# A change to a kernel

A Trainium2 kernel in raw Bass. Each change is traced through the code before it is run; then its result is given, and at the end why.

## The inputs

From the reference program:

~~~python
D_MODEL = 1024
BATCH = 1
SEQ = 1024
DEPTH = 1
N_MIXERS = 3
RMS_EPS = 1e-6
BLOCK = 128
NEG = -1e30
SWA_HEAD_DIM = 64
SWA_HEADS = D_MODEL // SWA_HEAD_DIM
SWA_KV_HEADS = SWA_HEADS // 8
SWA_GROUP = SWA_HEADS // SWA_KV_HEADS
WINDOW = 128
SB_HEAD_DIM = 64
SB_HEADS = D_MODEL // SB_HEAD_DIM
RET_QK_DIM = 256
RET_HEADS = D_MODEL // RET_QK_DIM
RET_V_DIM = 2 * RET_QK_DIM
D_FF = 4 * D_MODEL
N_A = len(range(0, DEPTH, N_MIXERS))
N_B = len(range(1, DEPTH, N_MIXERS))
N_C = len(range(2, DEPTH, N_MIXERS))
GRID_W = 64
CTX_LEN = 256
MLA_HEADS = 8
QK_NOPE = 64
QK_ROPE = 32
QK_DIM = QK_NOPE + QK_ROPE
V_DIM = 64
Q_LORA = 384
KV_LORA = 256
ROPE_THETA = 10000.0
Q_BLOCK = 128
F_GROUPS = 4
F_GROUP_DIM = 128
D_F = F_GROUPS * F_GROUP_DIM
OFF_Q = 0
OFF_KV = OFF_Q + Q_LORA
OFF_KPE = OFF_KV + KV_LORA
OFF_F = OFF_KPE + QK_ROPE
OFF_GA = OFF_F + D_F
OFF_GB = OFF_GA + D_MODEL
N_IN = OFF_GB + D_MODEL
N_EXPERTS = 16
D_EXPERT = 512
CAPACITY_FACTOR = 2
EPS = 1e-6
def setup_inputs(seed=0):
    out = dict(first_inputs(seed))
    for name, value in second_inputs(seed + 1).items():
        if name != "x":
            out[name + "_2"] = value
    return out
def setup_inputs(seed=0):
    import zlib
    import numpy as np
    out = dict(_drawn_inputs(seed))
    spreads = {}
    factors = {'attn_norm': 5.4,
     'mlp_norm': 3.021,
     'final_norm': 2.885,
     'swa_sinks': 2.858,
     'ctx_2': 8.0,
     'c_ctx_2': 8.0,
     'b_mod_2': 4.457,
     'norm1_g_2': 8.0,
     'q_a_norm_g_2': 8.0,
     'kv_a_norm_g_2': 8.0,
     'w_q_up_2': 4.603,
     'q_norm_g_2': 8.0,
     'k_norm_g_2': 8.0,
     'norm2_g_2': 8.0}
    for name, (base, spread) in spreads.items():
        noise = np.random.default_rng([zlib.crc32(name.encode()), seed]).standard_normal(out[name].shape)
        drawn = base * np.exp(spread * noise) if base else spread * noise
        out[name] = __import__('jax').numpy.asarray(drawn.astype(out[name].dtype))
    for name, factor in factors.items():
        out[name] = (out[name] * factor).astype(out[name].dtype)
    return out
~~~

## The kernel

This version passes the check below. Parts that the changes do not touch are left out, as marked.

~~~python
from contextlib import ExitStack
import numpy as np
import concourse.bass as bass
from concourse import mybir
F32 = mybir.dt.float32
F32R = mybir.dt.float32r
U32 = mybir.dt.uint32
ALU = mybir.AluOpType
ACT = mybir.ActivationFunctionType
AX = mybir.AxisListType
P = 128
T = 1024
# ... lines 13 to 15 left out
KB = 1024
MLA_SCALE = 96.0 ** -0.5
O_CONST = 0
O_RING = 7 * KB
N_RAW, N_HL = 3, 4
O_HL = O_RING + N_RAW * 4 * KB
O_X = O_HL + N_HL * 8 * KB
O_U = O_X + 32 * KB
O_V = O_U + 64 * KB
ARENA = O_V + 60 * KB
class Eng:
    def __init__(self, e):
        self.e, self.met = e, {}
    def wait_ge(self, sem, value):
        if self.met.get(id(sem), 0) < value:
# ... lines 31 to 34 left out
        self.sem, self.value, self.taken = sem, {}, 0
# ... lines 36 to 47 left out
class Loads:
    def __init__(self, sem):
        self.sem = sem
    def at(self, n):
        return self.sem, 16 * n
class Stage:
    def __init__(self, sem, name, pool=True):
        self.pe, self.act, self.dve = (Steps(sem(f"{name}_{e}")) for e in ("products", "act", "dve"))
        self.pool = Steps(sem(f"{name}_pool")) if pool else None
def build(nc, A, out):
    ctx = ExitStack()
    with ctx:
        _program(nc, A, out, ctx)
# ... lines 61 to 66 left out
def _program(nc, A, out, ctx):
    def sem(name):
        return ctx.enter_context(nc.semaphore(name))
    base = (nc.sbuf_base + 31) // 32 * 32
    ctx.enter_context(nc.sbuf_tensor("arena", [P, ARENA // 4], F32))
    psum = ctx.enter_context(nc.psum_tensor("psum", [P, 8, 512], F32))
    def at(name, shape, off, dt=F32):
        return nc.alloc_sbuf_tensor_at(name, [P] + list(shape), dt, offset=base + off)
    def pair(name, shape, off_hi, off_lo):
        return at(name + "_hi", shape, off_hi, F32R), at(name + "_lo", shape, off_lo, F32R)
    def bank(b, lo=0, hi=512):
        return psum[:, b, lo:hi]
    def two(b, c0=0, c1=1024):
        return psum[:, b:b + 2, :].rearrange("p b n -> p (b n)")[:, c0:c1]
    def half(i):
        return slice(512 * i, 512 * i + 512)
    ident = at("ident", [128], O_CONST)
    ones = at("ones", [128], O_CONST + 512)
    vec = at("vec", [128], O_CONST + 1024)
    mod = at("mod", [64], O_CONST + 1536)
    gq = at("gq", [32], O_CONST + 2048)
    gk = at("gk", [32], O_CONST + 2048 + 128)
    rope = at("rope", [8, 64], O_CONST + 3072)
    small = at("small", [128], O_CONST + 5120)
    st = at("st", [4, 16], O_CONST + 5632)
    modb = at("modb", [64], O_CONST + 5888)
    G1, G2, GF = vec[:, 0:8], vec[:, 8:16], vec[:, 16:24]
    N1, N2 = vec[:, 24:32], vec[:, 32:40]
    GQA, GKVA = vec[:, 40:43], vec[:, 43:45]
    BMOD = vec[:, 48:96]
    SINK = vec[:, 96:112]
    EPSV = vec[:, 112:113]
    INV1024, INV384, INV256 = vec[:, 113:114], vec[:, 114:115], vec[:, 115:116]
    INV_EPS, EPSEPS = vec[:, 117:119], vec[:, 119:120]
    GQD, GKD, GQK = vec[:, 124:125], vec[:, 125:126], vec[:, 126:127]
    consts, vec_in = Loads(sem("consts_in")), Loads(sem("vec_in"))
    def ident_rows(n):
        return ident[:, None, :].to_broadcast([P, n, P])
    def by_block(v, n):
        return v.unsqueeze(2).to_broadcast([P, n, P])
    turn = [0]
    def next_banks(n=1, but=()):
        b = turn[0]
        while b + n > 8 or set(but) & set(range(b, b + n)):
            b = (b + 1) % 8
        turn[0] = (b + n) % 8
        return b
    emptied = {}
    def claim(pe, b, n=1):
        for i in range(b, b + n):
            for mark in emptied.pop(i, ()):
                pe.wait_ge(*mark)
    def hand_over(b, n, *marks):
        for i in range(b, b + n):
            emptied[i] = marks
# ... lines 122 to 127 stand in the diff
    w_hl = [pair(f"w{i}", [1024], O_HL + i * 8 * KB, O_HL + i * 8 * KB + 4 * KB) for i in range(N_HL)]
    w_raw_free = [None] * N_RAW
    w_hi, w_lo = sem("w_hi_made"), sem("w_lo_made")
# ... lines 131 to 156 stand in the diff
        return src.rearrange("p (k c) -> p k c", c=x.side), both[:, :, 0, :], both[:, :, 1, :]
    def make_hi(act, upto):
        while made["hi"] <= min(upto, len(tiles) - 1):
            x = tiles[made["hi"]]
            act.wait_ge(*w_in[x.slot].at(x.load))
            if x.place_before is not None:
                act.wait_ge(*tiles[x.place_before].done)
            for mark in resume_at.get(made["hi"], ()):
                act.wait_ge(*mark)
            src, hi, _ = parts_of(x)
            act.e.activation(hi, src, ACT.Copy).then_inc(w_hi, 1)
            made["hi"] += 1
    def make_lo(dve, upto):
        while made["lo"] <= min(upto, len(tiles) - 1):
            x = tiles[made["lo"]]
            dve.wait_ge(w_hi, made["lo"] + 1)
            src, hi, lo = parts_of(x)
            dve.e.tensor_tensor(lo, src, f(hi), ALU.subtract).then_inc(w_lo, 1)
            made["lo"] += 1
    def use(pe, t):
        pe.wait_ge(w_lo, t + 1)
        return w_hl[tiles[t].place]
    def cols(w, k, n):
        return w[0][:, k * n:(k + 1) * n], w[1][:, k * n:(k + 1) * n]
    def ch(t, k, c0=0, c1=1024):
        return t[0][:, k, c0:c1], t[1][:, k, c0:c1]
    class Norm:
        def __init__(self, name, sg, n, sq, inv, width=T, slot=0, but=(), scale=None, col=0):
            self.name, self.s, self.n, self.sq, self.inv, self.w, self.slot = name, sg, n, sq, inv, width, slot
            self.nb, self.scale = width // P, scale
            self.col = slice(col, col + self.nb)
            self.banks = (self.nb + 3) // 4
            self.b_sum = next_banks(1, but)
            self.b = None
        def plan_banks(self, but=()):
            self.b = next_banks(self.banks, but)
        def buf(self, k):
            return self.sq[1 + k % (len(self.sq) - 1) if k else 0][:, 0:self.w]
        def square(self, act, k, x, *marks):
            for mark in marks:
                act.wait_ge(*mark)
            before = k - (len(self.sq) - 1)
            if before > 0:
                act.wait_ge(*self.s.dve(self.name, "add", before))
# ... lines 201 to 217 left out
        def root(self, act, *marks):
# ... lines 219 to 221 left out
            act.e.activation(st[:, self.slot, self.col], psum[:, self.b_sum, 0:self.nb], ACT.Sqrt,
                             bias=EPSV).then_inc(*self.s.act.one(self.name, "sd"))
        def diag(self, dve, dg, *marks):
            r = st[:, self.slot + 1, self.col]
            dve.wait_ge(*self.s.act(self.name, "sd"))
            dve.e.reciprocal(r, st[:, self.slot, self.col]).then_inc(*self.s.dve.one(self.name, "rs"))
# ... lines 228 to 250 left out
    class NormH(Norm):
        def __init__(self, name, sg, n, sq, inv, warm=None, **other):
            super().__init__(name, sg, n, sq, inv, **other)
            self.b_sums, self.warm_at = (self.b_sum, next_banks(1, other.get("but", ()))), warm
# ... lines 255 to 289 left out
        def root(self, act, i):
            act.wait_ge(*self.s.pe(self.name, "sum", i))
            act.e.activation(st[:, self.slot, 4 * i:4 * i + 4], psum[:, self.b_sums[i], 0:4], ACT.Sqrt,
                             bias=EPSV).then_inc(*self.s.act.one(self.name, "sd", i))
        def diag(self, dve, dg, i):
            r = st[:, self.slot + 1, 4 * i:4 * i + 4]
            dve.wait_ge(*self.s.act(self.name, "sd", i))
            dve.e.reciprocal(r, st[:, self.slot, 4 * i:4 * i + 4]).then_inc(*self.s.dve.one(self.name, "rs", i))
# ... lines 298 to 329 left out
    X = at("X", [8, 1024], O_X)
    x_in = [Loads(sem(f"x_in{i}")) for i in range(8)]
# ... lines 332 to 337 left out
    R = [at(f"R{i}", [1024], O_X + (18 + 4 * i) * KB) for i in range(2)]
    RX = at("RX", [1024], O_RING + 8 * KB)
# ... lines 340 to 356 left out
    def in_sp(sp):
        sp.e.dma_start(vec[:], A["vec"]).then_inc(vec_in.sem, 16)
        load_tile(sp, T_K)
        for k in range(8):
            sp.e.dma_start(X[:, k, :], A["xT"][:, k, :]).then_inc(x_in[k].sem, 16)
            if k == 0:
                load_tile(sp, T_V)
    def in_pool(pool):
        for dst, src in ((ident, "ident"), (ones, "ones"), (gq, "gq"), (gk, "gk"), (rope, "rope")):
            pool.e.dma_start(dst[:], A[src]).then_inc(consts.sem, 16)
    def in_act(act):
        make_hi(act, T_K)
        act.wait_ge(*vec_in.at(1))
        for k in range(8):
            if k == 1:
                make_hi(act, T_V)
# ... lines 373 to 380 left out
        make_hi(act, T_V + 1)
        for i in range(2):
            nm1.root(act, i)
    def in_dve(dve):
        make_lo(dve, T_K)
        dve.wait_ge(*vec_in.at(1))
        for k in range(8):
            if k == 1:
                make_lo(dve, T_V)
# ... lines 390 to 398 left out
        make_lo(dve, T_V + 1)
# ... lines 400 to 433 left out
    EX = [at(f"EX{z}", [8, 2, 256], O_X + 16 * z * KB) for z in range(2)]
    qr = at("qr", [2, 8, 2, 256], O_X)[:, :, 0, :, 0:128]
# ... lines 436 to 444 left out
    B_T, B_O = (0, 1), (kv_b[2], kv_b[3])
    bias_in = [Loads(sem(f"bias_in{i}")) for i in range(2)]
    spill_out = [Loads(sem(f"os_out{i}")) for i in range(2)]
    spill_in = [Loads(sem(f"os_in{i}")) for i in range(2)]
# ... lines 449 to 457 left out
    T_Q = [tile("w_q", j, ("q", j)) for j in range(8)]
# ... lines 459 to 524 left out
    for j in range(8):
        tiles[T_Q[j]].done = sw.pe("q", j, 1)
    w_raw_free[2] = [sw.dve("qr", 7, 1)]
# ... lines 528 to 535 left out
    def v_blocks(i, x):
        src = bank(B_T[i]).rearrange("p (n h d) -> p n h d", n=4, h=2)
        return src, vz[x][:, 4 * i:4 * i + 4, :].rearrange("p n (a d) -> p n a d", d=64)[:, :, 0:3:2, :]
    def turned(j, kb, ap):
        return ap.rearrange("p (h q) -> p h q", h=2)[:, :, 0:256 if kb < 7 else 128]
    def swa_pool(pool):
        for z in range(2):
            pool.wait_ge(*si.pe("n1", "sum", 1))
            pool.e.dma_start(bS[z][:], A["bias"][z]).then_inc(bias_in[z].sem, 16)
        for j in range(-1, 6):
# ... lines 546 to 551 left out
            if j + 3 < 8:
                pool.wait_ge(*sw.dve("max", j + 1, 7, 1))
                pool.e.dma_start(bS[(j + 3) % 2][:], A["bias"][j + 3]).then_inc(bias_in[(j + 3) % 2].sem, 16)
# ... lines 555 to 564 left out
    def spill(pool, j, i):
        for x, o in enumerate((Ohi, Olo)):
            pool.e.dma_start(A["os"][x, j, :, half(i)].bitcast(F32R), o[:, half(i)]).then_inc(spill_out[i].sem, 16)
    def reload(pool, j):
        for x in range(2):
            pool.e.dma_start(O1[x][:, j, :], A["os"][x, j].bitcast(F32R)).then_inc(spill_in[j // 5].sem, 16)
    def swa_act(act):
# ... lines 572 to 593 left out
        make_hi(act, T_Q[1])
# ... lines 595 to 597 left out
        for j in range(-1, 9):
            for s in range(8):
                now, nxt, far = 0 <= j < 8, j + 1 < 8, j + 2 < 8
                if s == 2 and j < 0:
                    for i in range(2):
                        src, d = v_blocks(i, 0)
                        act.wait_ge(*sw.pe("vt", i))
                        act.wait_ge(*sw.dve("vz0", 0))
                        act.e.activation(d, src, ACT.Copy).then_inc(*sw.act.one("vh", i))
# ... lines 607 to 643 left out
                if s == 5 and j + 3 < 8:
                    make_hi(act, T_Q[j + 3])
                if s == 5 and j in (5, 6):
                    make_hi(act, T_Q[7] + j - 4)
# ... lines 648 to 655 left out
    def swa_dve(dve):
# ... lines 657 to 691 left out
        make_lo(dve, T_Q[1])
        queries(0, 1)
        for j in range(-1, 9):
            for s in range(8):
                now, nxt, far = 0 <= j < 8, j + 1 < 8, j + 2 < 8
                if s == 3 and j < 0:
                    for i in range(2):
                        dve.wait_ge(*sw.act("vh", i))
                        dve.wait_ge(*sw.dve("vz0", 1))
                        src, d0 = v_blocks(i, 0)
                        dve.e.tensor_tensor(v_blocks(i, 1)[1], src, f(d0), ALU.subtract).then_inc(*sw.dve.one("vl", i))
# ... lines 703 to 763 left out
                if s == 7 and j + 3 < 8:
                    make_lo(dve, T_Q[j + 3])
                if s == 7 and j in (5, 6):
                    make_lo(dve, T_Q[7] + j - 4)
    def swa_pe(pe):
        def queries(j, i, ks):
            w = use(pe, T_Q[j])
# ... lines 771 to 863 left out
    xr_in = [Loads(sem(f"xr_in{i}")) for i in range(4)]
# ... lines 865 to 883 left out
    def so_pool(pool):
        for i in range(4):
            pool.wait_ge(*sw.pe("turn", 6 + i // 2, 7))
            pool.e.dma_start(X[:, 2 * i:2 * i + 2, :], A["xT"][:, 2 * i:2 * i + 2, :]).then_inc(xr_in[i].sem, 16)
# ... lines 888 to 903 left out
    def so_act(act):
# ... lines 905 to 907 left out
        for n in range(8):
            make_hi(act, T_SO[n] + 3)
# ... lines 910 to 921 left out
    def so_dve(dve):
# ... lines 923 to 926 left out
        for n in range(8):
            make_lo(dve, T_SO[n] + 3)
# ... lines 929 to 948 left out
    mraw_in = [Loads(sem(f"mraw_in{i}")) for i in range(2)]
    srow_in = Loads(sem("srow_in"))
    ml = Stage(sem, "mlp", pool=False)
    mlp = [("up", i) for i in range(6)]
    for g in range(8):
        mlp.append(("down", g))
# ... lines 955 to 1005 left out
    def row_load(pool, who):
# ... lines 1007 to 1010 left out
        pool.e.dma_start(srow[:], A[("c_b", "cc_b")[who]]).then_inc(srow_in.sem, 16)
    def mod_load(pool, n):
        if n < 128:
# ... lines 1014 to 1017 left out
            pool.e.dma_start(mraw[n % 2][:], A["w_mod"][mod_jobs[n][1]]).then_inc(mraw_in[n % 2].sem, 16)
# ... lines 1019 to 1038 left out
    def mlp_act(act):
        silu_row(act, 0)
        for what, i in mlp:
            if what == "up":
                make_hi(act, T_UP[i] + 3)
# ... lines 1044 to 1049 left out
            else:
                for n in range(8):
                    if n % 2 == 0:
                        make_hi(act, T_DN[i, n // 2] + 3)
# ... lines 1054 to 1073 left out
    def mlp_dve(dve):
        for what, i in mlp:
            if what == "up":
                make_lo(dve, T_UP[i] + 3)
# ... lines 1078 to 1090 left out
                    dve.e.tensor_tensor(lo, r, f(hi), ALU.subtract).then_inc(*ml.dve.one("lo", i, h))
            else:
                for n in range(8):
                    if n % 2 == 0:
                        make_lo(dve, T_DN[i, n // 2] + 3)
# ... lines 1096 to 1157 left out
    x1_out = [Loads(sem(f"x1_out{i}")) for i in range(4)]
    r1_out = Loads(sem("r1_out"))
# ... lines 1160 to 1219 left out
    def final_dve(dve):
        e = dve.e
        def t(k, x, *step):
            e.scalar_tensor_tensor(tmp[k % 2][:, x], X[:, k, x], SCF[:, k:k + 1], two(f_rb)[:, x], ALU.mult,
# ... lines 1224 to 1261 left out
    Y = pair("Y", [4, 1024], O_X, O_X + 16 * KB)
    cd_in = Loads(sem("cd_in"))
# ... lines 1264 to 1275 left out
    def four_pool(pool):
        for k in range(8):
            pool.wait_ge(*ml.dve("x", 7, k, 1))
            pool.e.dma_start(A["x1s"][:, k, :], X[:, k, :]).then_inc(x1_out[k // 2].sem, 16)
        pool.wait_ge(*fn.pe("sums", 1))
        pool.e.dma_start(cdr[:], A["dft_c"]).then_inc(cd_in.sem, 16)
        pool.wait_ge(*fn.dve("r1"))
        pool.e.dma_start(A["r1s"].rearrange("a (b p) -> p (a b)", p=P), r1, allow_slow_non_contiguous=True).then_inc(r1_out.sem, 16)
# ... lines 1284 to 1294 left out
    def four_act(act):
# ... lines 1296 to 1314 left out
        def z(g):
# ... lines 1316 to 1318 left out
            act.e.activation(Z[g % 2][0][:], two(g_b[g]), ACT.Copy).then_inc(*fo.act.one("z", g))
# ... lines 1320 to 1332 left out
        make_hi(act, T_F[3])
# ... lines 1334 to 1337 left out
        make_hi(act, T_DFT[1])
# ... lines 1339 to 1344 left out
        make_hi(act, T_DFT[1] + 1)
# ... lines 1346 to 1356 left out
        make_hi(act, T_DFT[1] + 2)
# ... lines 1358 to 1360 left out
    def four_dve(dve):
# ... lines 1362 to 1387 left out
        def z_lo(g):
            dve.wait_ge(*fo.act("z", g))
            e.tensor_tensor(Z[g % 2][1][:], two(g_b[g]), f(Z[g % 2][0][:]), ALU.subtract).then_inc(
# ... lines 1391 to 1410 left out
        make_lo(dve, T_F[3])
# ... lines 1412 to 1420 left out
        make_lo(dve, T_DFT[1])
# ... lines 1422 to 1430 left out
        make_lo(dve, T_DFT[1] + 1)
# ... lines 1432 to 1434 left out
        make_lo(dve, T_DFT[1] + 2)
# ... lines 1436 to 1499 left out
    ctx_in = Loads(sem("ctx_in"))
    ts_out = [Loads(sem(f"ts_out{i}")) for i in range(2)]
# ... lines 1502 to 1504 left out
    nc_ = Norm("nc", gb, 8, csq, INV1024, width=TC)
    for j in range(8):
# ... lines 1507 to 1529 left out
        T_GB.append(tile("w_gb", j, gb.pe("gb", j, 1)))
        T_FO.append(tile("w_fo", j, gb.pe("fo", j, 1), 512))
    def hc(k):
        return HC[:, k, :], HCl[k // 4][:, k % 4, :]
    def gates_b_pool(pool):
        pool.e.dma_start(cT[:], A["ctxT"]).then_inc(ctx_in.sem, 16)
        for j in range(8):
            pool.wait_ge(*gb.dve("fo", j, 1))
            pool.e.dma_start(A["ts"][j], tsb[j % 2][:]).then_inc(ts_out[j % 2].sem, 16)
    def gates_b_act(act):
        for j in range(8):
# ... lines 1541 to 1543 left out
            make_hi(act, T_GB[j] + 3)
# ... lines 1545 to 1552 left out
            make_hi(act, T_FO[j] + 3)
# ... lines 1554 to 1558 left out
    def gates_b_dve(dve):
        for j in range(8):
# ... lines 1561 to 1563 left out
            make_lo(dve, T_FO[j] + 3)
# ... lines 1565 to 1609 left out
    qs = [at(f"qs{i}", [1024], O_X + 4 * i * KB) for i in range(2)]
    ks = [at(f"ks{i}", [TA], O_X + (8 + 5 * i) * KB) for i in range(2)]
    ss, kss, qeps, rk, rk2 = (small[:, a:b] for a, b in ((0, 80), (80, 90), (90, 98), (98, 108), (108, 118)))
    kpT = at("kpT", [TA], O_X + 18 * KB)
    kpe = at("kpe", [10, 32], O_X + 30 * KB)
    twice = at("twice", [32], O_CONST + 2304)
    gas = [at(f"gas{i}", [1024], O_V + 4 * i * KB) for i in range(2)]
    ga_out = [Loads(sem(f"ga_out{i}")) for i in range(2)]
# ... lines 1618 to 1621 left out
    for k in range(3):
# ... lines 1623 to 1629 left out
        T_QA.append(tile("w_qa", k, la.pe("q", k, 1)))
    for k in range(2):
# ... lines 1632 to 1636 left out
        T_KVA.append(tile("w_kva", k, la.pe("k", k, 2)))
# ... lines 1638 to 1649 left out
    def plan_ga(j):
# ... lines 1651 to 1654 left out
        T_GA.append(tile("w_ga", j, la.pe("ga", j, 1)))
    def ga_act(act, j):
        make_hi(act, min(T_GA[j] + 3, T_VUP))
# ... lines 1658 to 1664 left out
        act.e.dma_start(A["gas"][j], gas[s][:]).then_inc(ga_out[s].sem, 16)
# ... lines 1666 to 1724 left out
    def latent_act(act):
        act.wait_ge(*gb.dve("fo", 7, 1))
        for k in range(3):
            make_hi(act, T_QA[k] + 3)
# ... lines 1729 to 1739 left out
        for k in range(2):
            make_hi(act, T_KVA[k] + 3)
# ... lines 1742 to 1747 left out
        make_hi(act, T_KPE + 3)
# ... lines 1749 to 1752 left out
    def latent_dve(dve):
        for k in range(3):
            make_lo(dve, T_QA[k] + 3)
# ... lines 1756 to 1764 left out
        for k in range(2):
            make_lo(dve, T_KVA[k] + 3)
# ... lines 1767 to 1774 left out
        make_lo(dve, T_KPE + 3)
# ... lines 1776 to 1780 left out
    Q = at("Q", [8, 768], O_X)
    K_ = at("K", [10, 768], O_V + 28 * KB)
    sA = [at(f"sA{i}", [768], O_X + (24 + 3 * i) * KB) for i in range(2)]
    sP = at("sP", [10, 32], O_X + 24 * KB)
# ... lines 1785 to 1792 left out
    for i3 in range(3):
# ... lines 1794 to 1797 left out
        T_QUP.append(tile("w_qup", i3, hd.pe("q", i3, 3), 768))
# ... lines 1799 to 1868 left out
    def heads_act(act):
        for i3 in range(3):
            make_hi(act, T_QUP[i3] + 3)
# ... lines 1872 to 1877 left out
        make_hi(act, T_KUP + 3)
# ... lines 1879 to 1884 left out
        for n in range(8):
# ... lines 1886 to 1889 left out
            if n == 3:
                make_hi(act, T_GA[3])
# ... lines 1892 to 1895 left out
        make_hi(act, T_GA[4])
# ... lines 1897 to 1901 left out
        make_hi(act, T_GA[5])
# ... lines 1903 to 1912 left out
    def heads_dve(dve):
        for i3 in range(3):
            make_lo(dve, T_QUP[i3] + 3)
# ... lines 1916 to 1919 left out
        make_lo(dve, T_KUP + 3)
# ... lines 1921 to 1931 left out
        for n in range(8):
# ... lines 1933 to 1935 left out
            if n == 3:
                make_lo(dve, T_GA[3])
# ... lines 1938 to 1947 left out
        make_lo(dve, T_GA[4])
# ... lines 1949 to 1958 left out
        make_lo(dve, T_GA[5])
# ... lines 1960 to 1966 left out
        for n in range(10):
# ... lines 1968 to 1972 left out
            if n == 6:
                make_lo(dve, T_GA[6])
        make_lo(dve, T_VUP)
    def v_dve(dve, n):
        (d, s), hi = v_copy(n, 1), v_copy(n, 0)[0]
# ... lines 1978 to 2014 left out
    F_AO = (len(tiles) - T_Q[7] - 1) % N_HL
# ... lines 2016 to 2021 left out
    MP = [pair(f"MP{i}", [512], o, o + 2 * KB) for i, o in enumerate((O_U + 60 * KB, hl_place(3),
                                                                      hl_place(3) + 4 * KB, O_X + 24 * KB))]
    o_low = [at(f"o_low{i}", [256], O_V + (25 + i) * KB) for i in range(2)]
    wide = [at(f"wide{i}", [4, P], O_X + (28 + 2 * i) * KB) for i in range(2)]
# ... lines 2026 to 2036 left out
    def s_chunk(n):
        u, t = divmod(n, 5)
# ... lines 2039 to 2045 left out
    def extra(n):
        u, t = divmod(n, 5)
        h, g = divmod(u, 4)
        x = {(2, 4): ("turn_q", h + 2, 0), (3, 4): ("turn_q", h + 2, 1), (0, 1): ("turn_k", h + 1, 2),
             (0, 4): ("turn_k", h + 1, 0), (1, 4): ("turn_k", h + 1, 1)}.get((g, t))
# ... lines 2051 to 2055 left out
    def exp_at(n):
        u, t = divmod(n, 5)
        m = {0: 2 * u + 3, 4: 2 * u + 4}.get(t, -1)
        return m if 0 <= m < 2 * N_U else None
    def pair_of(n):
        u, t = divmod(n, 5)
        h, g = divmod(u, 4)
        return 3 if u >= N_U - 2 else h // 2 - 1 if h in (2, 4, 6) else None
    def is_invert(n):
        u, t = divmod(n, 5)
        return t == 4 and (u % 4 == 1 and u // 4 in (2, 4, 6) or u == N_U - 2)
    def is_wide(n):
        u, t = divmod(n, 5)
        return t < 2 and (u % 4 == 2 and u // 4 in (2, 4, 6) or u == N_U - 1)
    def split_at(n):
        u, t = divmod(n, 5)
# ... lines 2072 to 2079 left out
    for n in STEPS:
        u, t = divmod(n, 5)
# ... lines 2082 to 2085 left out
        if 0 <= n < 5 * N_U:
# ... lines 2087 to 2089 left out
            t_last.append(("turn", n))
# ... lines 2091 to 2099 left out
        if x:
# ... lines 2101 to 2106 left out
            if x[0:2] != ("row", 3):
                t_last.append(x)
# ... lines 2109 to 2129 left out
    def v_at(n):
        return {-10: (2,), -5: (3,), -3: (4,), -2: (5,), -1: (6, 7), 0: (8, 9)}.get(n, ())
# ... lines 2132 to 2137 left out
    def attn_pe(pe):
# ... lines 2139 to 2160 left out
        for n in STEPS:
            u, t = divmod(n, 5)
# ... lines 2163 to 2178 left out
            for n0 in times_v_in(n):
                v, y = divmod(n0, 5)
# ... lines 2181 to 2190 left out
            for m_, c0, c1 in s_chunk(n):
                h, qb = divmod(m_, 8)
# ... lines 2193 to 2220 left out
    def attn_act(act):
# ... lines 2222 to 2254 left out
        for n in STEPS:
            u, t = divmod(n, 5)
# ... lines 2257 to 2287 left out
            if n in ao_made:
                make_hi(act, T_AO[ao_made[n]])
# ... lines 2290 to 2294 left out
    def attn_dve(dve):
        def turn_heads(who, h, i):
# ... lines 2297 to 2299 left out
            src = psum[0:96, t_bank(who, h, i), 0:w]
# ... lines 2301 to 2304 left out
            if who == "turn_q":
                m = dve.e.scalar_tensor_tensor(lo, src, GQK[0:96, :], f(hi), ALU.mult, ALU.subtract)
            else:
                m = dve.e.tensor_tensor(lo, src, f(hi), ALU.subtract)
# ... lines 2309 to 2340 left out
        for n in STEPS:
            u, t = divmod(n, 5)
            for b in v_at(n):
                v_dve(dve, b)
            if t == 2 and 0 < u <= N_U:
                v = u - 1
                h, g = divmod(v, 4)
# ... lines 2348 to 2377 left out
            if n in ao_made:
                make_lo(dve, T_AO[ao_made[n]])
# ... lines 2380 to 2391 left out
    r1_in = Loads(sem("r1_in"))
    x1_in = [Loads(sem(f"x1_in{i}")) for i in range(4)]
    ga_in = [Loads(sem(f"ga_in{i}")) for i in range(3)]
    ts_in = [Loads(sem(f"ts_in{i}")) for i in range(3)]
    mg = Stage(sem, "merge", pool=False)
    ao_b, wo_b = {}, {}
    T_AO, T_OUT = [], []
    turn[0] = 2
    for j in range(8):
# ... lines 2401 to 2410 left out
        T_AO.append(tile("w_ao", j, mg.pe("ao", j, 1), 512))
    for n in range(8):
# ... lines 2413 to 2426 left out
            if n:
                mg.dve.plan(("n4", "add", n))
        T_OUT.append(tile("w_out", n, mg.pe("wo", n, 1)))
    nm4 = NormH("n4", mg, 8, sq, INV1024, warm=123)
    mg.act.plan(("n4", "sq", 7, 0), ("n4", "sd", 0), ("n4", "sq", 7, 1), ("n4", "sd", 1))
    mg.dve.plan(("n4", "add", 7, 1))
    mg.pe.plan(("n4", "sum", 0), ("n4", "sum", 1))
    for i in range(2):
        resume_at[T_AO[i]] = [at_s.pe("logits", 55)]
    resume_at[T_AO[2]] = [at_s.pe("logits", 63)]
    resume_at[T_AO[3]] = [at_s.pe("times_v", 5 * N_U - 1)]
    def merge_pool(pool):
        def gates(j):
            if j > 2:
                pool.wait_ge(*mg.dve("sum", j - 3))
            pool.e.dma_start(gal[j % 3][:], A["gas"][j]).then_inc(ga_in[j % 3].sem, 16)
            if j > 2:
                pool.wait_ge(*mg.dve("lo", j - 3))
            pool.e.dma_start(tsl[j % 3][:], A["ts"][j]).then_inc(ts_in[j % 3].sem, 16)
        pool.e.dma_start(wr[:], A["w_r"]).then_inc(wr_in.sem, 16)
        for s in range(2):
            pool.wait_ge(*ts_out[s].at(4))
            pool.wait_ge(*ga_out[s].at(4))
        for j in range(2):
            pool.wait_ge(*at_s.pe("logits", 55 + 8 * j))
            gates(j)
        pool.wait_ge(*at_s.dve("split", 3, 1))
        gates(2)
        for i in range(4):
            pool.wait_ge(*x1_out[i].at(2))
            pool.e.dma_start(X[:, 2 * i:2 * i + 2, :], A["x1s"][:, 2 * i:2 * i + 2, :]).then_inc(x1_in[i].sem, 16)
        pool.wait_ge(*r1_out.at(1))
        pool.e.dma_start(r1b[:], A["r1s"].to_broadcast([P, 1024])).then_inc(r1_in.sem, 16)
        for j in range(3, 8):
            gates(j)
    def o_of(c, x):
        return oT[x][:, c, :].rearrange("p (b q) -> p b q", b=8)
    def merge_act(act):
        for j in range(8):
            make_hi(act, T_AO[min(j, 5)] + 4)
            if j < 7:
                act.wait_ge(*mg.dve("sum", j))
                act.e.activation(M[0][:, j, :], tsl[j % 3][:], ACT.Copy).then_inc(*mg.act.one("hi", j))
        for i in range(2):
            act.wait_ge(*mg.dve("sum", 7, i))
            act.e.activation(M[0][:, 7, half(i)], tsl[1][:, half(i)], ACT.Copy).then_inc(*mg.act.one("hi", 7, i))
        for n in range(8):
            make_hi(act, T_OUT[n] + 3)
            if n < 7:
                nm4.square(act, n, X[:, n, :], mg.dve("x", n, 1))
        nm4.warm(act)
        for i in range(2):
            nm4.square_half(act, i, X[:, 7, :], mg.dve("x", 7, i))
            nm4.root(act, i)
    def merge_dve(dve):
        def x1(n):
            dve.wait_ge(*x1_in[n // 2].at(1))
            dve.wait_ge(*r1_in.at(1))
            dve.e.scalar_tensor_tensor(X[:, n, :], X[:, n, :], GF[:, n:n + 1], r1b[:], ALU.mult, ALU.mult).then_inc(
                *mg.dve.one("x1", n))
        def gate(j, i):
            z = j % 3
            dve.wait_ge(*mg.pe("ao", j, i))
            dve.wait_ge(*ga_in[z].at(j // 3 + 1))
            dve.e.tensor_tensor(gal[z][:, half(i)], bank(ao_b[j, i]), gal[z][:, half(i)], ALU.mult).then_inc(
                *mg.dve.one("ga", j, i))
        def add(j, sl, *mark):
            dve.wait_ge(*mg.dve("ga", j, mark[0] if mark else 1))
            dve.wait_ge(*ts_in[j % 3].at(j // 3 + 1))
            dve.e.tensor_tensor(tsl[j % 3][:, sl], gal[j % 3][:, sl], tsl[j % 3][:, sl], ALU.add).then_inc(
                *mg.dve.one("sum", j, *mark))
        def low(j, sl, *mark):
            dve.wait_ge(*mg.act("hi", j, *mark))
            dve.e.tensor_tensor(M[1][:, j, sl], tsl[j % 3][:, sl], f(M[0][:, j, sl]), ALU.subtract).then_inc(
                *mg.dve.one("lo", j, *mark))
        every = slice(0, 1024)
        for j in range(7):
            gate(j, 0)
            if j:
                low(j - 1, every)
            gate(j, 1)
            add(j, every)
            make_lo(dve, T_AO[min(j, 5)] + 4)
        gate(7, 0)
        add(7, half(0), 0)
        low(6, every)
        gate(7, 1)
        low(7, half(0), 0)
        add(7, half(1), 1)
        low(7, half(1), 1)
        for n in range(8):
            make_lo(dve, T_OUT[n] + 3)
            if n == 0:
                x1(0)
            if n == 2:
                dve.wait_ge(*wr_in.at(1))
                dve.e.tensor_tensor(wrs[:], wr[:], by_expert(SC2), ALU.mult).then_inc(*mg.dve.one("wrs"))
            for i in range(2):
                dve.wait_ge(*mg.pe("wo", n, i))
                dve.wait_ge(*mg.dve("x1", n))
                dve.e.scalar_tensor_tensor(X[:, n, half(i)], bank(wo_b[n, i]), GT1[:, n:n + 1], X[:, n, half(i)],
                                           ALU.mult, ALU.add).then_inc(*mg.dve.one("x", n, i))
                if (n, i) == (7, 0):
                    nm4.add_half(dve, 0)
            if n < 7:
                x1(n + 1)
            if 0 < n < 7:
                nm4.add(dve, n)
        nm4.add_half(dve, 1)
    def merge_pe(pe):
        def ao(j, i, cs):
            b = ao_b[j, i]
            w = use(pe, T_AO[j])
            if 0 in cs:
                claim(pe, b)
            for c in cs:
                pe.wait_ge(*o_split(c)[i])
                m = mm3(pe.e, bank(b), cols(w, c, 128), ch(oT, c, 512 * i, 512 * i + 512), c == 0, c == 3)
            if 3 in cs:
                m.then_inc(*mg.pe.one("ao", j, i))
                hand_over(b, 1, mg.dve("ga", j, i))
        for cs in ((0, 1, 2), (3,)):
            for j in range(2):
                for i in range(2):
                    ao(j, i, cs)
        for j in range(2, 8):
            for i in range(2):
                ao(j, i, range(4))
        for n in range(8):
            w = use(pe, T_OUT[n])
            for i in range(2):
                b = wo_b[n, i]
                claim(pe, b)
                for k in range(8):
                    pe.wait_ge(*(mg.dve("lo", k) if k < 7 else mg.dve("lo", 7, i)))
                    m = mm3(pe.e, bank(b), cols(w, k, 128), ch(M, k, 512 * i, 512 * i + 512), k == 0, k == 7)
                m.then_inc(*mg.pe.one("wo", n, i))
                hand_over(b, 1, mg.dve("x", n, i))
    wr = at("wr", [8, 16], O_CONST + 6144)
# ... lines 2566 to 2584 left out
    row = [at(f"row{i}", [1024], O_V + (40 + 4 * i) * KB) for i in range(5)]
    dg2 = at("dg2", [8, P], O_U + 60 * KB)
    g2b = at("g2b", [1024], O_U + 40 * KB)
    wr_in = Loads(sem("wr_in"))
    row_out = [Loads(sem(f"row_out{i}")) for i in range(5)]
    rt = Stage(sem, "router", pool=False)
# ... lines 2591 to 2597 left out
    for r in range(16):
        row_b.append(next_banks(2))
# ... lines 2600 to 2613 left out
    def router_pool(pool):
        for r in range(16):
            pool.wait_ge(*rt.act("row", r))
            dst = A["h2s"] if r < 8 else out
            n = r % 8
            pool.e.dma_start(dst[n * P:n * P + P, :], row[r % 5][:]).then_inc(row_out[r % 5].sem, 16)
    def router_act(act):
# ... lines 2621 to 2625 left out
        act.e.activation(bB[:], two(bB_b), ACT.Copy).then_inc(*rt.act.one("bB"))
        act.e.activation(vec[:, 127:128], EPSV, ACT.Silu)
        for r in range(16):
# ... lines 2629 to 2632 left out
            act.e.activation(row[r % 5][:], two(row_b[r]), ACT.Copy, scale=scale).then_inc(*rt.act.one("row", r))
        make_hi(act, T_E0 + 3)
        act.wait_ge(*rt.pe("g2"))
        act.e.activation(g2b[:], two(g2_b), ACT.Copy).then_inc(*rt.act.one("g2"))
    def router_dve(dve):
# ... lines 2638 to 2700 left out
        make_lo(dve, T_E0 + 3)
        e.tensor_tensor(dg2[:], ident_rows(8), by_block(GT2, 8), ALU.mult).then_inc(*rt.dve.one("dg2"))
    def router_pe(pe):
# ... lines 2704 to 2748 left out
        for r in range(16):
# ... lines 2750 to 2754 left out
            for k in range(8):
                o, x = two(row_b[r])[:, k * P:k * P + P], X[:, k, n * P:n * P + P]
# ... lines 2757 to 2778 left out
    xg = [at(f"xg{i}", [1024], O_U + 4 * i * KB) for i in range(2)]
    xe = [pair(f"xe{i}", [8, P], O_U + (8 + 8 * i) * KB, O_U + (12 + 8 * i) * KB) for i in range(2)]
    hs = at("hs", [512], O_U + 24 * KB)
    hv = at("hv", [512], O_U + 26 * KB)
    hT = pair("hT", [4, P], O_U + 28 * KB, O_U + 30 * KB)
    ye = [at(f"ye{i}", [1024], O_U + (32 + 4 * i) * KB) for i in range(2)]
    xg_in = [Loads(sem(f"xg_in{i}")) for i in range(2)]
    ye_out = [Loads(sem(f"ye_out{i}")) for i in range(2)]
    moe = Stage(sem, "moe", pool=False)
    xe_b, gu_b, ht_b, ye_b = next_banks(2), [next_banks() for _ in range(2)], next_banks(), next_banks(2)
    T_G, T_D = {}, {}
    T_E0 = len(tiles)
    def plan_gu(e_, c):
        for y in range(2):
            moe.pe.plan(("gu", e_, c, y))
            T_G[e_, c, y] = tile("w_e", 12 * e_ + 2 * c + y, moe.pe("gu", e_, c, y))
    def plan_turn(e_):
        moe.pe.plan(("turn", e_))
        moe.act.plan(("xe", e_))
        moe.dve.plan(("xe", e_))
    for steps in (moe.pe.plan, moe.act.plan, moe.dve.plan):
        for h in range(2):
            steps(("turn" if steps == moe.pe.plan else "xe", 0, h))
    for c in range(4):
        if c == 3:
            plan_turn(1)
        plan_gu(0, c)
    moe.act.plan(("silu", 0))
    moe.dve.plan(("hv", 0))
    for e_ in range(16):
        for c in range(4):
            if e_ < 15:
                plan_gu(e_ + 1, c)
            if c == 0:
                moe.pe.plan(("ht", e_))
                moe.act.plan(("ht", e_))
                moe.dve.plan(("ht", e_))
            if c == 1 and e_:
                moe.dve.plan(("ye", e_ - 1))
            if c == 2 and e_ < 14:
                plan_turn(e_ + 2)
        if e_ < 15:
            moe.act.plan(("silu", e_ + 1))
            moe.dve.plan(("hv", e_ + 1))
        for c in range(4):
# ... lines 2824 to 2840 stand in the diff
    def gather(pool, e_):
        i = e_ % 2
        if e_ > 1:
            pool.wait_ge(*moe.pe("turn", *((0, 1) if e_ == 2 else (e_ - 2,))))
        else:
            pool.wait_ge(*rt.pe("row", 7))
            for k in range(5):
                pool.wait_ge(*row_out[k].at(2 if k < 3 else 1))
        pool.wait_ge(*rt.dve("icol"))
        pool.e.indirect_dma_start(
            out=xg[i][:], out_offset=None, in_=A["h2s"],
            in_offset=bass.IndirectOffsetOnAxis(ap=icol[:, e_:e_ + 1], axis=0)).then_inc(xg_in[i].sem, 16)
    def moe_pool(pool):
        for e_ in range(3):
            gather(pool, e_)
        for e_ in range(16):
            i = e_ % 2
            if e_ < 13:
                gather(pool, e_ + 3)
            pool.wait_ge(*moe.dve("ye", e_))
            if e_:
                pool.wait_ge(*ye_out[1 - i].at((e_ + 1) // 2))
            else:
                for k in range(5):
                    pool.wait_ge(*row_out[k].at(4 if k == 0 else 3))
            pool.e.indirect_dma_start(
                out=out, out_offset=bass.IndirectOffsetOnAxis(ap=icol[:, e_:e_ + 1], axis=0), in_=ye[i][:],
                in_offset=None, compute_op=ALU.add).then_inc(ye_out[i].sem, 16)
    def flat(y):
        return y[:].rearrange("p a b -> p (a b)")
    def moe_act(act):
        def turn_in(e_):
            act.wait_ge(*moe.pe("turn", e_))
            if e_ > 1:
                act.wait_ge(*moe.pe("gu", e_ - 2, 3, 1))
            act.e.activation(flat(xe[e_ % 2][0]), two(xe_b), ACT.Copy).then_inc(*moe.act.one("xe", e_))
        def silu(e_):
            act.wait_ge(*moe.pe("gu", e_, 3, 0))
            if e_:
                act.wait_ge(*moe.dve("hv", e_ - 1))
            act.e.activation(hs[:], bank(gu_b[0]), ACT.Silu).then_inc(*moe.act.one("silu", e_))
        act.wait_ge(*rt.pe("row", 7))
        for h in range(2):
            act.wait_ge(*moe.pe("turn", 0, h))
            act.e.activation(flat(xe[0][0])[:, half(h)], bank(xe_b + h), ACT.Copy).then_inc(*moe.act.one("xe", 0, h))
        for c in range(4):
            if c == 3:
                turn_in(1)
            make_hi(act, T_G[0, c, 1] + 3)
        silu(0)
        for e_ in range(16):
            for c in range(4):
                if e_ < 15:
                    make_hi(act, T_G[e_ + 1, c, 1] + 3)
# ... lines 2895 to 2901 left out
            if e_ < 15:
                make_hi(act, T_D[e_, 0] + 3)
                silu(e_ + 1)
            for c in range(4):
                make_hi(act, T_D[e_, c] + 3)
    def moe_dve(dve):
        def turn_in(e_):
            hi, lo = xe[e_ % 2]
            dve.wait_ge(*moe.act("xe", e_))
            dve.e.tensor_tensor(flat(lo), two(xe_b), f(flat(hi)), ALU.subtract).then_inc(*moe.dve.one("xe", e_))
# ... lines 2912 to 2917 left out
        def scale(e_):
# ... lines 2919 to 2923 left out
            dve.e.scalar_tensor_tensor(ye[e_ % 2][:], two(ye_b), gcol[:, e_:e_ + 1], g2b[:], ALU.mult,
# ... lines 2925 to 2929 left out
        for c in range(4):
            if c == 3:
                turn_in(1)
            make_lo(dve, T_G[0, c, 1] + 3)
        times(0)
        for e_ in range(16):
            for c in range(4):
                if e_ < 15:
                    make_lo(dve, T_G[e_ + 1, c, 1] + 3)
# ... lines 2939 to 2946 left out
            if e_ < 15:
                make_lo(dve, T_D[e_, 0] + 3)
                times(e_ + 1)
            for c in range(4):
                make_lo(dve, T_D[e_, c] + 3)
        scale(15)
    def moe_pe(pe):
        def turn_in(e_):
# ... lines 2955 to 2957 left out
            for k in range(8):
                m = pe.e.transpose(two(xe_b)[:, k * P:k * P + P], xg[e_ % 2][:, k * P:k * P + P], ident[:])
# ... lines 2960 to 3007 left out
    with nc.Block() as block:
        @block.sync
        def _(e):
            sp = Eng(e)
            in_sp(sp)
            weights_sp(sp)
            sp.wait_ge(*ye_out[0].at(8))
            sp.wait_ge(*ye_out[1].at(8))
            for k in range(5):
                sp.wait_ge(*row_out[k].at(4 if k == 0 else 3))
# ... lines 3018 to 3043 left out
def constants():
# ... lines 3045 to 3059 left out
    c["rope"] = np.ascontiguousarray(r.reshape(8, 128, 64).transpose(1, 0, 2))
# ... lines 3061 to 3072 left out
def lay_out(x, attn_norm, mlp_norm, final_norm, swa_w_qkv, swa_sinks, swa_w_o, mlp_w_up, mlp_w_down,
# ... lines 3074 to 3077 left out
    def cols(w, n):
        k, m = w.shape
        return np.ascontiguousarray(
            w.reshape(k // 128, 128, m // n, n).transpose(2, 1, 0, 3).reshape(m // n, 128, k // 128 * n))
    def vec(v):
        return v.reshape(-1, 128).T
    r = dict(c)
    r["xT"] = np.ascontiguousarray(x[0].T.reshape(8, 128, 1024).transpose(1, 0, 2))
    r["ctxT"] = np.ascontiguousarray(ctx_2[0].T.reshape(8, 128, 256).transpose(1, 0, 2))
    v = np.zeros((128, 128), np.float32)
    for a, o in ((attn_norm[0], 0), (mlp_norm[0], 8), (final_norm, 16), (norm1_g_2[0], 24), (norm2_g_2[0], 32),
                 (q_a_norm_g_2[0], 40), (kv_a_norm_g_2[0], 43), (b_mod_2[0], 48)):
        v[:, o:o + a.size // 128] = vec(a)
    pairs = np.arange(16).reshape(2, 8).T.reshape(-1)
    v[:, 96:112] = swa_sinks[0][pairs][None, :]
    v[:, 112:117] = np.array([EPS, 1 / 1024, 1 / 384, 1 / 256, 1 / 96], np.float32)
    v[:, 117:120] = np.array([1 / 1024, EPS / 1024, EPS * EPS], np.float32)
    v[:, 124:126] = 1
    v[0:64, 124], v[0:64, 125] = q_norm_g_2[0][0:64], k_norm_g_2[0][0:64]
    r["vec"] = v
    r["gq"] = np.ascontiguousarray(np.broadcast_to(q_norm_g_2[0][64:96], (128, 32)))
    r["gk"] = np.ascontiguousarray(np.broadcast_to(k_norm_g_2[0][64:96], (128, 32)))
    w = swa_w_qkv[0]
    r["w_k"], r["w_v"] = cols(w[:, 1024:1152], 128), cols(w[:, 1152:1280], 128)
    r["w_q"] = cols(w[:, 0:1024].reshape(1024, 16, 64)[:, pairs].reshape(1024, 1024), 128)
    r["w_so"] = cols(swa_w_o[0].reshape(16, 64, 1024)[pairs].reshape(1024, 1024), 128)
    r["w_up"] = cols(mlp_w_up[0], 128)
    r["w_dn"] = np.ascontiguousarray(
        mlp_w_down[0].reshape(8, 4, 128, 4, 256).transpose(0, 3, 2, 1, 4).reshape(32, 128, 1024))
    r["w_mod"] = np.ascontiguousarray(w_mod_2[0].T.reshape(48, 128, 2, 512).transpose(0, 2, 1, 3).reshape(96, 128, 512))
    r["c_b"] = np.ascontiguousarray(np.broadcast_to(c_2[0], (128, 1024)))
    r["cc_b"] = np.ascontiguousarray(np.broadcast_to(c_ctx_2, (128, 1024)))
    w = w_in_2[0]
    r["w_qa"], r["w_kva"] = cols(w[:, 0:384], 128), cols(w[:, 384:640], 128)
    r["w_kpe"] = cols(w[:, 640:672], 32)
    r["w_f"] = cols(w[:, 672:1184], 128)
    r["w_ga"], r["w_gb"] = cols(w[:, 1184:2208], 128), cols(w[:, 2208:3232], 128)
    r["w_qup"] = cols(w_q_up_2[0], 256)
    w = w_kv_up_2[0].reshape(256, 8, 128)
    r["w_kup"] = cols(w[:, :, :64].reshape(256, 512), 512)
    r["w_vup"] = cols(w[:, :, 64:].reshape(256, 512), 512)
    r["w_ao"], r["w_fo"] = cols(w_o_attn_2[0], 128), cols(w_fourier_2[0], 128)
    r["w_out"] = cols(w_out_2[0], 128)
    r["w_r"] = np.ascontiguousarray(w_router_2[0].reshape(8, 128, 16).transpose(1, 0, 2))
    g = w_e_gate_2[0].reshape(16, 4, 2, 128, 512).transpose(0, 1, 3, 2, 4).reshape(16, 4, 128, 1024)
# ... lines 3123 to 3129 stand in the diff
    import concourse.bacc as _bacc
    from concourse.bass_utils import run_bass_kernel_spmd as _run
    nc = _bacc.Bacc("TRN2", target_bir_lowering=False, num_devices=1)
    arrays, A = {}, {}
    for name, a in lay_out(**{k: np.asarray(v) for k, v in inputs.items()}).items():
        arrays[f"in_{name}"] = a
        A[name] = nc.dram_tensor(f"in_{name}", a.shape, F32, kind="ExternalInput").ap()
    for name, shape in SCRATCH.items():
        A[name] = nc.dram_tensor(name, shape, F32, kind="Internal").ap()
    out = nc.dram_tensor("out_0", (1024, 1024), F32, kind="ExternalOutput").ap()
    build(nc, A, out)
    r = _run(nc, [arrays], core_ids=[0])
    return r.results[0]["out_0"].reshape(1, 1024, 1024)
~~~

## The check

Each version is built for the chip and then run in the instruction-level simulator with its race detector on. The run must end, and the outputs must be finite and agree with the reference within bounds. A version can fail by a data race, a semaphore race, a deadlock, NaN or inf, wrong values, a read of memory that it has not written, or a refusal by the build. The simulator fills memory that was never written with NaN and refuses most reads of bytes that still belong to an earlier tile.

## Change 1, to the kernel above

~~~diff
--- before.py
+++ after.py
@@ -122,6 +122,7 @@
     class Tile:
         def __init__(self, name, i, width, done):
             self.name, self.i, self.width, self.done, self.side = name, i, width, done, 0
+            self.two = None
     tiles = []
     w_raw = [at(f"raw{i}", [1024], O_RING + i * 4 * KB) for i in range(N_RAW)]
     w_in = [Loads(sem(f"raw_in{i}")) for i in range(N_RAW)]
@@ -131,26 +132,38 @@
     def tile(name, i, done, width=1024):
         tiles.append(Tile(name, i, width, done))
         return len(tiles) - 1
-    def place_tiles(ring, first_ring, few, n_few):
+    def place_tiles(pairs, first_pair, few, n_few):
         assert n_few % few == 0
         slot_last, place_last, count = {}, {}, {}
         for t, x in enumerate(tiles):
-            x.slot = t % few if t < n_few else t % N_RAW if t < first_ring else ring[(t - first_ring) % len(ring)]
+            if t >= first_pair:
+                n, x.two = divmod(t - first_pair, 2)
+            x.slot = t % few if t < n_few else t % N_RAW if t < first_pair else pairs[n % len(pairs)]
             x.place = few if t == few else t % few if t < n_few else (t - n_few) % N_HL
             x.raw_before, x.place_before = slot_last.get(x.slot), place_last.get(x.place)
-            x.load = count[x.slot] = count.get(x.slot, 0) + 1
-            slot_last[x.slot], place_last[x.place] = t, t
+            if x.two != 1:
+                count[x.slot] = count.get(x.slot, 0) + 1
+            x.load = count[x.slot]
+            place_last[x.place] = t
+            if x.two != 0:
+                slot_last[x.slot] = t
     def load_tile(sp, t):
         x = tiles[t]
+        if x.two == 1:
+            return
         if x.raw_before is not None:
             sp.wait_ge(w_lo, x.raw_before + 1)
         for mark in (w_raw_free[x.slot] or ()) if x.load == 1 else ():
             sp.wait_ge(*mark)
-        sp.e.dma_start(w_raw[x.slot][:, 0:x.width], A[x.name][x.i]).then_inc(w_in[x.slot].sem, 16)
+        if x.two == 0:
+            sp.e.dma_start(w_raw[x.slot][:], A[x.name][x.i // 2]).then_inc(w_in[x.slot].sem, 16)
+        else:
+            sp.e.dma_start(w_raw[x.slot][:, 0:x.width], A[x.name][x.i]).then_inc(w_in[x.slot].sem, 16)
     made = {"hi": 0, "lo": 0}
     resume_at = {}
     def parts_of(x):
-        src, (hi, lo) = w_raw[x.slot][:, 0:x.width], w_hl[x.place]
+        o = 1024 * (x.two or 0)
+        src, (hi, lo) = w_raw[x.slot][:, o:o + x.width], w_hl[x.place]
         if not x.side:
             return src, hi[:, 0:x.width], lo[:, 0:x.width]
         both = hi[:, 0:2 * x.width].rearrange("p (k s c) -> p k s c", s=2, c=x.side)
@@ -2824,17 +2837,20 @@
             moe.pe.plan(("down", e_, c))
             T_D[e_, c] = tile("w_e", 12 * e_ + 8 + c, moe.pe("down", e_, c))
     moe.dve.plan(("ye", 15))
-    ring_a = [at(f"rawe{i}", [1024], O_V + 4 * i * KB) for i in range(15)]
-    ring_x = [at(f"rawx{i}", [1024], O_X + 4 * i * KB) for i in range(8)]
-    for i in range(15):
+    pair_of_raw = [at("rawp", [2048], O_RING)]
+    pair_a = [at(f"rawe{i}", [2048], O_V + 8 * i * KB) for i in range(7)]
+    pair_x = [at(f"rawx{i}", [2048], O_X + 8 * i * KB) for i in range(4)]
+    lasts = {t % N_RAW: t for t in range(T_E0 - N_RAW, T_E0)}
+    w_raw_free.append([(w_lo, lasts[0] + 1), (w_lo, lasts[1] + 1)])
+    for i in range(7):
         free = [mg.pe("n4", "sum", 1), mg.dve("lo", 7, 1)]
-        if i >= 10:
+        if i >= 5:
             free += [row_out[k].at(4 if k == 0 else 3) for k in range(5)]
         w_raw_free.append(free)
-    w_raw_free += [[rt.pe("row", 15)]] * 8
-    w_raw += ring_a + ring_x
-    w_in += [Loads(sem(f"ring_in{i}")) for i in range(23)]
-    place_tiles([(T_E0 + k) % N_RAW for k in range(N_RAW)] + list(range(N_RAW, N_RAW + 23)), T_E0, 2, T_Q[7] + 1)
+    w_raw_free += [[rt.pe("row", 15)]] * 4
+    w_raw += pair_of_raw + pair_a + pair_x
+    w_in += [Loads(sem(f"pair_in{i}")) for i in range(12)]
+    place_tiles(list(range(N_RAW, N_RAW + 12)), T_E0, 2, T_Q[7] + 1)
     def weights_sp(sp):
         for t in range(2, len(tiles)):
             load_tile(sp, t)
@@ -3123,7 +3139,8 @@
     u = w_e_up_2[0].reshape(16, 4, 2, 128, 512).transpose(0, 1, 3, 2, 4).reshape(16, 4, 128, 1024)
     d = w_e_down_2[0].reshape(16, 4, 128, 1024)
     r["w_e"] = np.stack([g[:, 0], u[:, 0], g[:, 1], u[:, 1], g[:, 2], u[:, 2], g[:, 3], u[:, 3],
-                         d[:, 0], d[:, 1], d[:, 2], d[:, 3]], 1).reshape(192, 128, 1024)
+                         d[:, 0], d[:, 1], d[:, 2], d[:, 3]], 1).reshape(96, 2, 128, 1024).transpose(0, 2, 1, 3).reshape(
+                             96, 128, 2048)
     return r
 SCRATCH = {"os": (2, 6, 128, 1024), "x1s": (128, 8, 1024), "r1s": (1, 1024), "ts": (8, 128, 1024), "gas": (8, 128, 1024), "h2s": (1024, 1024)}
 def kernel(**inputs):
~~~

### Trace

1. The hunks in order.
   - `Tile` gains `self.two = None`.
   - `place_tiles` takes `pairs, first_pair`. From `first_pair` on, two tiles share one slot, one load number and one DMA.
   - `load_tile` returns for `two == 1` and, for `two == 0`, loads the whole slot from `A[x.name][x.i // 2]`.
   - `parts_of` adds offset `1024 * (x.two or 0)`.
   - The ring buffers change. The 15 + 8 buffers of 4 KB plus raw0..2 become `rawp` (8 KB at O_RING), 7 buffers `rawe` in V and 4 buffers `rawx` in X. `w_raw_free`, `w_in` and the `place_tiles` arguments follow.
   - `w_e` in DRAM goes from (192, 128, 1024) to (96, 128, 2048).

2. List lengths. `w_raw` holds indices 0..2, then `pair_of_raw` at 3, `pair_a` at 4..10 and `pair_x` at 11..14, 15 in all. `w_in` has 3 + 12 = 15. `w_raw_free` has 3, one append (index 3), seven appends (4..10) and four more (11..14), also 15. `range(N_RAW, N_RAW + 12)` is 3..14. All three lists line up, so slot 3 has the `lasts` marks, slots 4..10 the `free` lists and slots 11..14 `rt.pe("row", 15)`. There were 23 ring semaphores and there are now 12, so the semaphore supply does not grow.

3. Address ranges. O_RING = 7 KB, O_HL = 19 KB, O_X = 51 KB, O_U = 83 KB, O_V = 147 KB, and the arena ends at 207 KB. `rawp` covers 7..15 KB, which is raw0 and raw1 exactly; raw2 at 15..19 KB is not touched by it. `rawe6` ends at 147 + 56 = 203 KB, inside V. `rawx3` ends at 51 + 32 = 83 KB, exactly the end of X. No growth and no overlap with the `xg`, `xe`, `hT`, `ye` or `g2b` areas in U.

4. Does each pair of tiles really hold adjacent `w_e` indices, with the first even? The plan order is `plan_gu(0, c)` for c = 0..3, giving i = 0..7. For e_ = 0 it is `plan_gu(1, c)`, giving 12..19, then `T_D[0, c]` with i = 8..11. For e_ = 7 it is 96..103, then 92..95. For e_ = 15 there is no gu and only 188..191. Each group has an even number of tiles and starts at an even i, because 12e, 12e + 2c and 12e + 8 are all even. With `T_E0 = len(tiles)` taken before the first, `divmod(t - first_pair, 2)` gives two = 0 for even i and two = 1 for i + 1. The total is 8 + 15·8 + 16·4 = 192 tiles, 96 pairs. No pair straddles a gap such as (7, 12), since 7 closes its pair.

5. Does the DRAM layout match? The stack on axis 1 is (16, 12, 128, 1024). `reshape(96, 2, 128, 1024)` makes row 6e + m hold items 2m and 2m + 1 of expert e. `transpose(0, 2, 1, 3)` gives (96, 128, 2, 1024), and the last reshape puts item 2m in columns 0..1023 and item 2m + 1 in 1024..2047. For i = 12e + 2m, `x.i // 2` = 6e + m. For i = 93, tile two = 1 reads columns 1024.. of row 46, loaded by i = 92. That agrees with `o = 1024 * (x.two or 0)` and `w_raw[x.slot][:, o:o + x.width]`, width 1024. The DMA destination `w_raw[slot][:]` is [128, 2048] F32, the same shape as the source, with no cast, so the SP queue is legal for it.

6. Load counts. For pair 0: tile T_E0 has slot 3, count goes to 1, load = 1. Tile T_E0+1 leaves the count alone and takes load = 1. Pair 12 returns to slot 3 with load 2 for both, and pair 95 is slot 3 + 95 % 12 = 14 with load 8. `make_hi` waits `w_in[x.slot].at(x.load)`, 16 per load, and each load makes one +16. Both halves wait on the same full count, which the Trainium skill's DMA page gives as the point where all the data has landed. Tiles below T_E0 have two = None, so `!= 1` and `!= 0` both hold and their counts and `slot_last` are as before.

7. Reuse of a slot. `slot_last` is only written when `two != 0`, so for pair 12 `raw_before` = T_E0 + 1, the second half of pair 0. `load_tile` waits `w_lo >= T_E0 + 2`. `make_lo` increments `w_lo` in tile order from the subtract that reads `src`, and that subtract waits `w_hi`, incremented by the ACT copy that read the same `src`. Both halves are therefore read by both engines before the refill. Could two DMAs on one pair semaphore be in flight together? No: the same wait implies that `make_hi` passed the earlier count. The second half is skipped by the `return` and creates no second write.

8. First use of `rawp`. Its slot has no `raw_before`, so the protection is `[(w_lo, lasts[0] + 1), (w_lo, lasts[1] + 1)]`. `lasts` maps residue to the last tile before T_E0 in that raw slot, and those tiles use `t % N_RAW` since they are past `n_few`. So the last readers of raw0 and raw1 are both waited for, and their loads had landed before those reads. Suspicion: does the loss of the raw2 wait leave anything open? Nothing new is written in raw2's bytes, so that wait has nothing left to protect. The tuples unpack in `sp.wait_ge(*mark)` as (sem, value), the form that `load_tile` itself uses.

9. First use of `rawe`. `row` occupies V + 40..60 KB. `rawe0..4` cover 0..40 KB and wait `n4 sum 1` and `lo 7 1`; the old buffers 0..9 covered the same 40 KB under the same marks. `rawe5` (40..48) and `rawe6` (48..56) also wait `row_out[k]` at 4 for k = 0 and 3 otherwise. There are 16 rows: k = 0 gets r = 0, 5, 10, 15 (4), and the others 3. Those counts mean every row store has completed. The threshold `i >= 5` times 8 KB equals 40 KB, so no `rawe` below it reaches into `row0`.

10. First use of `rawx`. X is overwritten after `rt.pe("row", 15)`, the row transposes that read `X[:, k, ...]`. The old buffers took the same 32 KB under the same mark. Router lines that might read X on other engines are left out; the mark and region are unchanged and SP reaches it at tile offset 16 instead of 18, so a hidden reader would have to be held only by SP's waits before that point. Those earlier waits in both versions include all the `row_out` marks and no `w_lo` value from the w_e tiles, because no slot has been reused yet. The protection is therefore the same set of waits.

11. Can the coarser loads close a cycle? SP meets the `row_out` marks at pair 6 (tile offset 12, before at 13). Rows come from `router_act` before its `make_hi(act, T_E0 + 3)`, and `router_pool` drains them before `moe_pool`, so no row needs a w_e tile. `make_hi(T_E0 + 3)` needs only pairs 0 and 1, whose marks belong to the weights before and to the merge. Pair 1 waits `n4 sum 1`, issued in the merge's count by `router_pe`. In steady state pair n waits `w_lo` of tiles at most 23 below its second one, while `make_hi` looks ahead 3. The halves converted first depend on DMAs already issued. Pair 95 waits for pair 83's second tile, T_E0 + 167, whose conversion needs only earlier pairs. No cycle.

12. Places in `w_hl`. `x.place` and `place_before` formulas are untouched, and `place_last[x.place] = t` is still written for every tile. The waits on `tiles[x.place_before].done` stay one for one. Name clashes: `pair_of_raw`, `pair_a` and `pair_x` shadow neither `pair` nor `pair_of`; in `place_tiles`, `n` is read only in the branch `t >= first_pair`, where it was set.

13. Weighing. Layout, index pairing, counts, reuse waits and first-use marks all close. The riskiest new access is the first `rawp` DMA over raw0 and raw1, closed by `w_raw_free.append([(w_lo, lasts[0] + 1), (w_lo, lasts[1] + 1)])`. The next is `rawe5` over `row0`, closed by `if i >= 5`. The forecast is that the version runs to the end with the same values.

Verdict before the run: it passes the check (chance of passing: 95 in 100).

### Result

The version deadlocked.

~~~text
DeadlockException: Deadlock detected!
simulate(): machine quiescent with 41 timeline(s) still parked — deadlock:
  Core 0: SP waits for PE, PE waits for DVE, DVE waits for ACT, ACT waits for SP.
  Core 0: SP is stuck at I-589 (EventSemaphore, just before k
~~~

## Trying a fix

The message, cut after "just before k", puts SP at I-589 in a ring SP, PE, DVE, ACT. Assuming, as is likely, that `T_OUT[7]` is T_E0 - 1, `make_hi(act, T_OUT[n] + 3)` at n = 7 reaches T_E0 + 2. It formerly sat in one of raw0..2, with only a w_lo mark. With `divmod(t - first_pair, 2)` it opens pair 1 in `rawe0`, whose load waits `mg.pe("n4", "sum", 1)`. That sum needs DVE's `nm4.add_half(dve, 1)`, but DVE's matching `make_lo` waits for ACT's copy, and ACT waits for the load before squaring chunk 7. The merge must stop its look-ahead on both engines at pair 0. Dropping the n4 mark would instead expose V to an early overwrite. The router's look-ahead stands after the merge.

~~~diff
--- before.py
+++ after.py
@@ -2485,5 +2485,5 @@
             act.e.activation(M[0][:, 7, half(i)], tsl[1][:, half(i)], ACT.Copy).then_inc(*mg.act.one("hi", 7, i))
         for n in range(8):
-            make_hi(act, T_OUT[n] + 3)
+            make_hi(act, min(T_OUT[n] + 3, T_E0 + 1))
             if n < 7:
                 nm4.square(act, n, X[:, n, :], mg.dve("x", n, 1))
@@ -2529,5 +2529,5 @@
         low(7, half(1), 1)
         for n in range(8):
-            make_lo(dve, T_OUT[n] + 3)
+            make_lo(dve, min(T_OUT[n] + 3, T_E0 + 1))
             if n == 0:
                 x1(0)
~~~

At n = 7 ACT and DVE ask only for T_E0 + 1, in pair 0, whose load waits w_lo values made by n = 4. Chunk 7's squares and sums then finish and release pair 1. The router's existing calls up to T_E0 + 3 make the two deferred tiles, in the same order on both engines. No count or address moves. The remaining risk is a left-out router line that relied on the third tile, or another fault hidden behind the deadlock. Chance of passing: 91 in 100.

The patched version passed the check.

The run confirms that capping both look-aheads cures the deadlock; the patched version was not run on a chip, and neither `min` line was tested alone. The try leaned on left-out lines for `T_OUT[7]` = T_E0 - 1. The pass bears that out, since with a lower `T_OUT[7]` neither `min` would have changed anything. Its forecast's "the two deferred tiles" is wrong: the cap defers one, T_E0 + 2, since T_E0 + 3 was already the router's. Given up is that tile's conversion inside the merge. The paired loads stay.

## Why change 1 failed

A look-ahead may ask only for a tile whose load can finish before the work that the asking engine still owes. The rule comes from program order on each engine. Before the change, the three raw slots carried T_E0..T_E0 + 2, so no merge call met the V buffers' marks. By the code, the semaphore waits are circular, so a chip would hang as well (not run).

The trace in hindsight. Step 11 went wrong. It wrote "Pair 1 waits `n4 sum 1`, issued in the merge" and went on to "No cycle", taking the router's `make_hi(T_E0 + 3)` as the request to examine. It did not take the merge's own look-ahead calls at their last trip.

Step 9 compared the `rawe` marks with the old ones by address only. The marks used to begin at tile T_E0 + 3; after the change they begin at T_E0 + 2, one tile inside the merge's reach.

A count in step 11 is also off: pair n waits for the tile 23 below its first one, 24 below its second. The pass in step 13 falls with step 11.

To carry over. When a change to a weight ring moves which tile first meets a buffer's free marks, take every lookahead call such as `make_hi(act, T_OUT[n] + 3)` at its last trip and check that no engine asks for that tile before it has done its part of the work the marks wait for.
